# A change to a kernel

A Trainium2 kernel in Tile. Each change is traced through the code before it is run; then its result is given, and at the end why.

## The inputs

From the reference program:

~~~python
D_MODEL = 1024
BATCH = 1
SEQ = 1024
DEPTH = 1
EPS = 1e-6
POOL_WINDOWS = (2, 4, 8, 16)
N_POOL_GROUPS = len(POOL_WINDOWS)
POOL_WIDTH = D_MODEL // 2
POOL_GC = POOL_WIDTH // N_POOL_GROUPS
HEAD_DIM = 64
N_Q_HEADS = (D_MODEL // 2) // HEAD_DIM
N_KV_HEADS = 2
GROUP = N_Q_HEADS // N_KV_HEADS
ATTN_WIDTH = N_Q_HEADS * HEAD_DIM
KV_WIDTH = N_KV_HEADS * HEAD_DIM
WINDOW = 128
BLOCK = 128
NEG_INF = -1e30
ROPE_THETA = 500000.0
ROT_DIM = HEAD_DIM // 4
N_BRANCHES = 2
GATE_WIDTH = N_BRANCHES * D_MODEL
IN_SPLITS = (POOL_WIDTH, POOL_WIDTH + ATTN_WIDTH, POOL_WIDTH + ATTN_WIDTH + KV_WIDTH,
             POOL_WIDTH + ATTN_WIDTH + 2 * KV_WIDTH)
IN_WIDTH = POOL_WIDTH + ATTN_WIDTH + 2 * KV_WIDTH + GATE_WIDTH
D_FF = 4 * D_MODEL
kernel_name = "hybrid_pool_swa_sink_gated_block"
_drawn_inputs = setup_inputs
def setup_inputs(seed: int = 0) -> dict:
    key = jax.random.key(seed)
    ks = jax.random.split(key, 16)
    nrm = jax.random.normal
    f32 = jnp.float32
    def gain(k):
        return 1.0 + 0.1 * nrm(k, (DEPTH, D_MODEL), f32)
    return {
        "x": nrm(ks[0], (BATCH, SEQ, D_MODEL), f32),
        "g_mix_pre": gain(ks[1]),
        "w_in": nrm(ks[2], (DEPTH, D_MODEL, IN_WIDTH), f32) * D_MODEL ** -0.5,
        "b_in": 0.02 * nrm(ks[3], (DEPTH, IN_WIDTH), f32),
        "w_pool": nrm(ks[4], (DEPTH, N_POOL_GROUPS, POOL_GC, POOL_GC), f32) * POOL_GC ** -0.5,
        "pool_scale": 1.0 + 0.1 * nrm(ks[5], (DEPTH, POOL_WIDTH), f32),
        "attn_sinks": 0.5 * nrm(ks[6], (DEPTH, N_Q_HEADS), f32),
        "w_branch_pool": nrm(ks[7], (DEPTH, POOL_WIDTH, D_MODEL), f32) * POOL_WIDTH ** -0.5,
        "w_branch_attn": nrm(ks[8], (DEPTH, ATTN_WIDTH, D_MODEL), f32) * ATTN_WIDTH ** -0.5,
        "w_out": nrm(ks[9], (DEPTH, D_MODEL, D_MODEL), f32) * D_MODEL ** -0.5,
        "g_mix_post": gain(ks[10]),
        "g_mlp_pre": gain(ks[11]),
        "w_up": nrm(ks[12], (DEPTH, D_MODEL, D_FF), f32) * D_MODEL ** -0.5,
        "w_down": nrm(ks[13], (DEPTH, D_FF, D_MODEL), f32) * D_FF ** -0.5,
        "g_mlp_post": gain(ks[14]),
    }
def setup_inputs(seed=0):
    import zlib
    import numpy as np
    out = dict(_drawn_inputs(seed))
    spreads = {}
    factors = {'b_in': 3.3, 'attn_sinks': 8.0}
    for name, (base, spread) in spreads.items():
        noise = np.random.default_rng([zlib.crc32(name.encode()), seed]).standard_normal(out[name].shape)
        drawn = base * np.exp(spread * noise) if base else spread * noise
        out[name] = __import__('jax').numpy.asarray(drawn.astype(out[name].dtype))
    for name, factor in factors.items():
        out[name] = (out[name] * factor).astype(out[name].dtype)
    return out
~~~

## The kernel

This version passes the check below. Parts that the changes do not touch are left out, as marked.

~~~python
import numpy as np
from contextlib import ExitStack
import concourse.bass as bass
import concourse.tile as tile
from concourse import mybir
from concourse._compat import with_exitstack
F32 = mybir.dt.float32
F32R = mybir.dt.float32r
AF = mybir.ActivationFunctionType
ALU = mybir.AluOpType
AX = mybir.AxisListType
P = 128
S = 1024
D = 1024
NT = S // P
NK = D // P
EPS = 1e-6
NEG = -1e30
WINDOWS = (2, 4, 8, 16)
NH = 8
HD = 64
ROT = 16
THETA = 500000.0
F = 4096
NF = F // P
HEAD_ORDER = (0, 4, 1, 5, 2, 6, 3, 7)
PASSES = ((0, 0), (0, 1), (1, 0))
C_ID = 0
C_MASK = C_ID + P
C_COS = C_MASK + 2 * P
C_SIN = C_COS + NT * 8
C_CNT = C_SIN + NT * 8
C_N = C_CNT + 16
V_G = 0
V_BU = V_G + 8
V_BG = V_BU + 4
V_PS = V_BG + 16
V_GM = V_PS + 4
V_N = V_GM + 8
@with_exitstack
def block_kernel(ctx: ExitStack, tc, xt, x, consts, vecs, sinks, b_qkv, g_post, g_mlp_post,
                 w_qkv, w_u, w_g, w_pool, w_bp, w_ba, w_o, w_up, w_dn, x1_dram, spill, y_dram, wbp_dram, f_dram, r_dram, out):
    nc = tc.nc
    act, dve, pool, pe = nc.scalar, nc.vector, nc.gpsimd, nc.tensor
    cp = ctx.enter_context(tc.tile_pool(name="cp", bufs=1))
    bcp = ctx.enter_context(tc.tile_pool(name="bcp", bufs=2))
    st = ctx.enter_context(tc.tile_pool(name="st", bufs=3))
    wp = ctx.enter_context(tc.tile_pool(name="wp", bufs=6))
    sp = ctx.enter_context(tc.tile_pool(name="sp", bufs=3))
    psa_pool = tc.tile_pool(name="psa", bufs=1, space=bass.MemoryType.PSUM)
    psum = {"pool": psa_pool.__enter__(), "bufs": {"sc": 1, "at": 3, "mm": 3}}
    z_dram, u_dram = (spill[i:j] for i, j in ((0, 16), (16, 20)))
    sum_dram = [[spill[i] for i in rows] for rows in ((20,), (21,), (22, 28), (23, 29, 30, 31))]
    t_dram = {n: spill[24 + i].rearrange("p (k n) -> p k n", n=512)
              for i, n in enumerate(("T1", "T3", "T2", "T4"))}
    cnt = [0]
    def nm(s):
        cnt[0] += 1
        return f"{s}_{cnt[0]}"
    def stage(shape):
        return st.tile([P] + shape, F32, tag="st", name=nm("st"))
    def wslot(shape):
        return wp.tile([P] + shape, F32R, tag="wh", name=nm("wh"))
    yp_pool = tc.tile_pool(name="yy", bufs=4, side="right")
    yy = yp_pool.__enter__()
    ga_ = ctx.enter_context(tc.tile_pool(name="ga", bufs=6))
    ap_pool = tc.tile_pool(name="ap", bufs=1)
    ap_ = ap_pool.__enter__()
    def at(tag, bufs, shape, dt=F32):
        return ap_.tile([P] + shape, dt, tag=tag, name=nm(tag), bufs=bufs)
    def bank(tag, shape=None):
        return psum["pool"].tile([P] + (shape or [512]), F32, tag=tag, name=nm(tag), bufs=psum["bufs"][tag])
    def small(n=8, tag="sm"):
        return sp.tile([P, n], F32, tag=tag, name=nm(tag))
    def flat(t):
        return t.rearrange("p a b -> p (a b)")
    def f32(ap):
        return ap.bitcast(F32)
    def split(hi, lo, src, eng=dve, first=None):
        if first is None:
            act.copy(hi, src)
        else:
            first.tensor_copy(hi, src)
        eng.tensor_tensor(lo, src, f32(hi), ALU.subtract)
    def rsqrt(out_r, sums, n):
        s = small()
        act.activation(s[:, :n], sums, AF.Sqrt, scale=1.0 / D, bias=eps)
        ms = small()
        dve.tensor_scalar(ms[:, :n], sums, 1.0 / D, EPS, ALU.mult, ALU.add)
# ... lines 90 to 99 left out
    ROOT_D = D ** -0.5
# ... lines 101 to 119 left out
    cst = cp.tile([P, C_N], F32, name="cst")
    vec = cp.tile([P, V_N], F32, name="vec")
    ssq = cp.tile([P, NT], F32, name="ssq")
    ms1 = cp.tile([P, NT], F32, name="ms1")
    eps_y = cp.tile([P, NT], F32, name="eps_y")
    cp.tile([P, 40], F32, name="room")
    snk = cp.tile([P, NH], F32, name="snk")
    nsnk = cp.tile([P, NH], F32, name="nsnk")
    r1 = cp.tile([P, NT], F32, name="r1")
    eps = cp.tile([P, 1], F32, name="eps")
    dve.memset(eps, EPS)
    pad = sp.tile([P, 32], F32, name="pad", bufs=1)
# ... lines 132 to 134 left out
    warm = small(1, "warm")
    act.activation(warm, eps, AF.Identity)
    ident = cst[:, C_ID:C_ID + P]
    from_prev = cst[:, C_MASK:C_MASK + P].bitcast(mybir.dt.uint32)
    own_t = cst[:, C_MASK + P:C_MASK + 2 * P]
    neg = pad[:, :1]
    def bcast(src, n):
        t = bcp.tile([P, 1024], F32, tag="bc", name=nm("bc"))
        nc.sync.dma_start(t[:, :n], src.unsqueeze(0).broadcast_to([P, n]))
        return t
    xpool = tc.tile_pool(name="xp", bufs=16, side="right", reuse_waits="tile")
# ... lines 146 to 148 left out
    zeros = xp.tile([P, 2, 512], F32R, tag="x", name="zeros")
    dve.memset(f32(zeros[:, 0, :]), 0.0)
    def mm_q(n, k, bq):
        for j, (xh, h) in enumerate(PASSES):
            pe.matmul(bq, xs_[k][n // 4][:, xh, n % 4 * P:(n % 4 + 1) * P], wq[k][:, h, :],
                      start=k == 0 and j == 0, stop=k == NK - 1 and j == 2)
    def bkv_of(n):
        return bkv[n // 2 * 2][:, n % 2, :] if n < 4 else bkv[n][:, 0, :]
    def mm_kv(n, k, joint=False):
        for j, (xh, h) in enumerate(PASSES):
            pe.matmul(bkv_of(n), xs_[k][n // 4][:, xh, n % 4 * P:(n % 4 + 1) * P],
                      wkv[k // 2][:, h, k % 2, :], start=k == 0 and j == 0 and not (joint and n % 2),
                      stop=k == NK - 1 and j == 2 and not (joint and n % 2 == 0))
# ... lines 162 to 167 left out
    def token_square(n):
        t = at("s8", 3, [D])
        nc.sync.dma_start(t, x[n])
        act.activation(t, t, AF.Square, accum_out=ssq[:, n:n + 1])
    def cast_x(t, xs, gk, c, o):
        d = slice(c.start - o, c.stop - o)
        act.activation(t[:, 0, d], xs[:, c], AF.Identity, scale=gk)
        dve.scalar_tensor_tensor(t[:, 1, d], xs[:, c], gk, f32(t[:, 0, d]), ALU.mult, ALU.subtract)
    QUARTER, FIRST, SECOND = slice(0, 128), slice(0, 512), slice(512, 1024)
    REST = slice(128, 512)
    owed_x = []
    for k in range(NK):
# ... lines 180 to 192 left out
        if k < 2:
            owed_x.append((k, xs))
        elif k == 2:
            for k_, x_ in owed_x:
                nc.sync.dma_start(x_[:, SECOND], xt[k_][:, SECOND])
        halves_ = [xp.tile([P, 2, 512], F32R, tag="x", name=nm("x")) for _ in range(2)]
        gk = vec[:, V_G + k:V_G + k + 1]
        q = wslot([2, 512]) if k < 6 else ga_.tile([P, 2, 512], F32R, tag="ga", name=nm("wq"))
        if k % 2 == 0:
            wkv.append(ga_.tile([P, 2, 2, 256], F32R, tag="ga", name=nm("wkv")))
        kv = wkv[-1]
        xs_.append(halves_)
        if k == 0:
            split(q[:, 0, :], q[:, 1, :], ws[:, :512])
# ... lines 207 to 218 left out
        if k >= 2:
            token_square(k - 2)
        wq.append(q)
        for n in range(4):
            mm_q(n, k, bq[n])
# ... lines 224 to 236 left out
    def pre_qkv(n):
        tf = yy.tile([P, 1024], F32, tag="y", name=nm("y")) if n in (2, 3) else at("qkv", 3, [1024])
# ... lines 239 to 247 left out
        b = sp.tile([P, 10, 2, 8], F32, tag="rb", name=nm("rb"), bufs=1)
# ... lines 249 to 254 left out
    def split_v(src, tag, bufs):
        t = at(tag, bufs, [2, 2, HD], F32R)
        split(t[:, :, 0, :], t[:, :, 1, :], src, pool, pool)
        return t.rearrange("p a l d -> p a (l d)")
# ... lines 259 to 283 left out
    SCALE = HD ** -0.5
    def wide(ap):
        return ap.unsqueeze(1).unsqueeze(1).broadcast_to([P, 2, 2, P])
# ... lines 287 to 304 left out
    def score_prev(n, g):
        s4, other = prev.pop((n, g))
        dve.copy_predicated(s4, wide(from_prev), other)
    def softmax_max(n):
        s8 = scores[n].rearrange("p a b k -> p (a b) k")
        nmx, es, den = (sp.tile([P, NH], F32, tag=t, name=nm(t)) for t in ("nmx", "es", "den"))
        dve.tensor_reduce(nmx, s8, AX.X, ALU.max)
        dve.scalar_tensor_tensor(nmx, nmx, -SCALE, nsnk, ALU.mult, ALU.min)
        dve.tensor_tensor(es, snk, nmx, ALU.add)
        soft[n] = s8, nmx, es, den
    def softmax_exp(n, heads):
        s8, nmx, es, den = soft[n]
        if heads[0] == 0:
            act.activation(es, es, AF.Exp)
        for h in heads:
            act.activation(s8[:, h], s8[:, h], AF.Exp, scale=SCALE, bias=nmx[:, h:h + 1], accum_out=den[:, h:h + 1])
    def softmax_scale(n):
        s8, nmx, es, den = soft.pop(n)
        dve.tensor_tensor(den, den, es, ALU.add)
        dve.reciprocal(den, den)
        dve.tensor_tensor(s8, s8, den.unsqueeze(2).broadcast_to([P, NH, P]), ALU.mult)
    probs = {}
    def attend_t(n):
        s8 = scores.pop(n)
        pt = [at("s4", 4, [NH, P], F32R) for _ in range(2)]
        for kv in range(2):
            b = bank("at", [4, P])
            for m in range(4):
                pe.transpose(b[:, m], s8[:, kv, m], ident)
            split(*(t[:, 4 * kv:4 * kv + 4] for t in pt), b)
        probs[n] = pt, None
    def attend_own(n):
        if n:
            pt = probs[n][0]
            pc = [at("s4", 4, [NH, P], F32R) for _ in range(2)]
            for t, s in zip(pc, pt):
                dve.tensor_tensor(t, f32(s), own_t.unsqueeze(1).broadcast_to([P, NH, P]), ALU.mult)
            probs[n] = pt, pc
    def attend_v(n):
        pt, pc = probs.pop(n)
        yt = yy.tile([P, 2, 4, P], F32, tag="y", name=nm("yt"))
# ... lines 346 to 357 left out
    rb = bcp.tile([P, 1024], F32, tag="bc", name="rb_all")
    def make_rb():
        nc.sync.dma_start(r_dram.rearrange("n p -> p n"), r1)
        nc.sync.dma_start(rb, r_dram.rearrange("n p -> (n p)").unsqueeze(0).broadcast_to([P, S]))
    def load_w(src, shape):
        ws = stage(shape)
        nc.sync.dma_start(ws, src)
        hi, lo = wslot(shape), wslot(shape)
        split(hi, lo, ws)
        return hi, lo
    def mm_fm(bs, whi, wlo, rhs, nk):
        for k in range(nk):
            for th in range(2):
                for hl in range(2):
                    pe.matmul(bs[th], whi[:, k, :], rhs(k, hl, th), start=k == 0 and hl == 0, stop=False)
            for th in range(2):
                pe.matmul(bs[th], wlo[:, k, :], rhs(k, 0, th), start=False, stop=k == nk - 1)
    def xr(k, hl, th):
        return xs_[k][th][:, hl, :]
    OPERAND = {1: "B11", 2: "B21", 3: "B22", 4: "T4", 5: "T1", 6: "T2", 7: "T3"}
    class Pairs:
        def __init__(self, src, big, result, close_first, close0, close1):
            self.src, self.big, self.result = src, big, result
            self.close_first, self.close0, self.close1 = close_first, close0, close1
            self.X = {n: [None] * 4 for n in OPERAND.values()}
            self.raw, self.w, self.sums, self.f0, self.b1 = {}, {}, {}, {}, {}
        def sum_tile(self, p):
            return ga_.tile([P, 2, 4, P], F32, tag="ga", name=nm("ws"))
        def load(self, f, t=None):
            t = stage([NK, P]) if t is None else t
            nc.sync.dma_start(t, self.src[f])
            self.raw[f] = t
        def operand(self, p, i):
            r0, r1_ = self.raw[2 * p], self.raw.get(2 * p + 1)
            if i in (5, 6, 3):
                if p not in self.sums:
                    self.sums[p] = self.sum_tile(p)
                    dve.tensor_tensor(self.sums[p][:, 0], r1_[:, :4], r1_[:, 4:], ALU.add)
                src, s2 = self.sums[p][:, 0], self.sums[p][:, 1]
                if i == 6:
                    dve.tensor_tensor(s2, src, r0[:, :4], ALU.subtract)
                    src = s2
                elif i == 3:
                    src = r0[:, 4:]
                    dve.tensor_tensor(src, src, s2, ALU.subtract)
            elif i == 7:
                src = r0[:, :4]
                dve.tensor_tensor(src, r0[:, :4], r1_[:, :4], ALU.subtract)
            else:
                src = r0[:, :4] if i == 1 else r0[:, 4:] if i == 2 else r1_[:, 4:]
            t = self.big([2, 4, P]) if i in (5, 6, 7) and p else wslot([2, 4, P])
            split(t[:, 0], t[:, 1], src)
            self.w[p, i] = t
        def prepare(self, p):
            self.load(2 * p)
            self.operand(p, 1)
            self.operand(p, 2)
        def mm(self, b, p, i, kts=range(4), after=False):
            w, xo = self.w[p, i], self.X[OPERAND[i]]
            for kt in kts:
                for j, (wh, xh) in enumerate(PASSES):
                    pe.matmul(b, w[:, wh, kt, :], xo[kt][:, xh, :], start=not after and kt == 0 and j == 0,
                              stop=kt == 3 and j == 2, skip_group_check=after)
        def m1(self, p, b, f=None):
            self.b1[p] = b
            self.mm(b, p, 1)
            self.f0[p] = self.result() if f is None else f
            act.copy(self.f0[p][:, 512:], b)
        def m2(self, p):
            b = self.b1.pop(p)
            self.mm(b, p, 2, after=True)
            self.close_first(self.f0[p][:, :512], b)
        def rest(self, p, f1, b6, b7, b5, done=(), side=lambda: None, b4=None):
            f0 = self.f0.pop(p)
            u2 = f0[:, 512:]
# ... lines 433 to 461 left out
    def flush(todo):
        while todo:
            todo.pop(0)()
    def ar(shape):
        return ga_.tile([P] + shape, F32R, tag="ga", name=nm("ar"))
    def load_u(gi):
        ws = stage([NK, P])
        nc.sync.dma_start(ws, w_u[gi])
        def parts():
            wu[gi] = wslot([NK, P]), wslot([NK, P])
            split(*wu[gi], ws)
        between[1].append(parts)
    def load_wb(gi):
        ws = stage([D])
        nc.sync.dma_start(ws, w_bp[gi])
        def parts():
            hi, lo = wb[gi] = wslot([D]), wslot([D])
            sc = vec[:, V_PS + gi:V_PS + gi + 1]
            act.activation(hi, ws, AF.Identity, scale=sc)
            dve.scalar_tensor_tensor(lo, ws, sc, f32(hi), ALU.mult, ALU.subtract)
        between[0].append(parts)
    def shifted(gi, i):
        src = sum_dram[gi][i - 1] if i else u_dram[gi]
        pool.dma_start(sum_dram[gi][i][:, 1 << i:], src[:, :S - (1 << i)], accum_op=ALU.add)
    def u_half(gi, th):
        if th == 0:
            ut[gi] = ga_.tile([P, S], F32, tag="ga", name=nm("u"))
# ... lines 489 to 505 left out
    def wb_half(gi, dj):
        if dj == 0:
            wt[gi] = ga_.tile([P, D], F32, tag="ga", name=nm("wt"))
# ... lines 509 to 514 left out
        def out():
            act.copy(t[:, sl], b)
            if dj == 1:
                nc.sync.dma_start(wbp_dram[:, :, gi, :].rearrange("m c n -> c m n"),
                                  t.rearrange("c (m n) -> c m n", n=P))
        between[dj].append(out)
    ut, wt, wpts, held = {}, {}, [], [False]
    def others():
        for n in range(4, NT):
# ... lines 524 to 536 left out
            if n == 4:
                late.append(lambda: pre_qkv(4))
            else:
                pre_qkv(n)
        wps = stage([4, P])
        nc.sync.dma_start(wps, w_pool)
        between[0].append(lambda: split(wpt[:, 0], wpt[:, 1], wps))
        wpt = bcp.tile([P, 2, 4, P], F32R, tag="bc", name="wpt")
        wpts.append(wpt)
        for gi in (3, 2, 1, 0):
            load_wb(gi)
            if gi:
                load_u(gi - 1)
            yield from u_half(gi, 0)
            for g, i in {2: ((3, 0),), 1: ((3, 1), (2, 0)), 0: ((3, 2), (2, 1), (1, 0))}.get(gi, ()):
                shifted(g, i)
            if gi < 3:
                yield from wb_half(gi + 1, 1)
            yield from u_half(gi, 1)
            for g, i in {2: ((3, 1),), 1: ((3, 2), (2, 1)), 0: ((3, 3),)}.get(gi, ()):
                nc.sync.dma_start(sum_dram[g][i], sum_dram[g][i - 1], max_dma_last_dim=4096)
            yield from wb_half(gi, 0)
        yield from wb_half(0, 1)
    def release():
        held[0] = False
        while len(held) > 1:
            flush(between[held.pop()])
    stream = others()
    owed = [0.0]
    def fill(t):
        owed[0] += t
        while owed[0] > 0:
            c = next(stream, None)
            if c is None:
                owed[0] = 0.0
                return
            owed[0] -= c
    def pool_in(gi, u, t):
        w, bias, step = WINDOWS[gi], vec[:, V_BU + gi:V_BU + gi + 1], 1 << len(sum_dram[gi])
        act.activation(u, u, AF.Identity, bias=bias)
        while step < w:
            n = y_place()
            dve.tensor_tensor(n[:, step:], t[:, step:], t[:, :S - step], ALU.add)
            dve.tensor_copy(n[:, :step], t[:, :step])
            t, step = n, 2 * step
        edge = t[:, :w - 1]
        dve.scalar_tensor_tensor(edge, edge, float(w), cst[:, C_CNT:C_CNT + w - 1], ALU.mult, ALU.mult)
        act.activation(t, t, AF.Identity, bias=bias, scale=1.0 / w)
        dve.tensor_tensor(u, t, u, ALU.subtract)
    def y_place():
        return flat(yy.tile([P, 2, 512], F32, tag="y", name=nm("t")))
    def gate_first(f, b):
        dve.tensor_tensor(f, b, rb[:, :512], ALU.mult)
    def gate_close(m, f):
        act.activation(f, f, AF.Sigmoid, bias=vec[:, V_BG + m:V_BG + m + 1])
        nc.scalar.dma_start(z_dram[m], f)
    def gate_close0(m, f):
        dve.tensor_tensor(f[:, 512:], f[:, 512:], rb[:, 512:], ALU.mult)
        gate_close(m, f)
    def gate_close1(m, f):
        dve.tensor_tensor(f, f, rb, ALU.mult)
        gate_close(m, f)
    def gate_result():
        return flat(yy.tile([P, 2, 512], F32, tag="y", name=nm("z")))
    gt = Pairs(w_g, ar, gate_result, gate_first, gate_close0, gate_close1)
    raw_x = {}
    def load_x(kt, place):
        for k in (kt, 4 + kt):
            t = place()
            nc.sync.dma_start(t, xt[k])
            raw_x.setdefault(kt, []).append(t)
    def build_gate(kt, place):
        ab = raw_x.pop(kt)
        act.activation(ab[0], ab[0], AF.Identity, scale=vec[:, V_G + kt:V_G + kt + 1])
        gb = vec[:, V_G + 4 + kt:V_G + 5 + kt]
        a0, a1, b0, b1 = (t[:, th * 512:(th + 1) * 512] for t in ab for th in range(2))
# ... lines 613 to 616 left out
        yield
        for name, src in (("T2", b1), ("T1", a0), ("T3", a1), ("T4", b0)):
            t = place()
            split(t[:, 0, :], t[:, 1, :], src)
            gt.X[name][kt] = t
        yield
    for kt in range(4):
        for n, (k, th) in (("B11", (kt, 0)), ("B21", (4 + kt, 0)), ("B22", (4 + kt, 1))):
            gt.X[n][kt] = xs_[k][th]
    LOW, HIGH = range(4), range(4, 8)
    with tc.manual_schedule(engines={mybir.EngineType.PE, mybir.EngineType.DVE, mybir.EngineType.Activation}):
# ... lines 628 to 658 left out
        for n in range(NT):
# ... lines 660 to 683 left out
            if n == 6:
                load_x(0, lambda: at("qkv", 3, [S]))
            elif n == 7:
                gt.prepare(0)
# ... lines 688 to 696 left out
        load_x(1, lambda: ga_.tile([P, S], F32, tag="ga", name=nm("xr")))
        for _ in build_gate(0, lambda: xp.tile([P, 2, 512], F32R, tag="x", name=nm("T"))):
# ... lines 699 to 701 left out
    psum["pool"] = ctx.enter_context(tc.tile_pool(name="ps", bufs=4, space=bass.MemoryType.PSUM,
                                                reuse_waits="tile"))
    psum["bufs"] = {"at": 4, "mm": 4}
    gp_pool = tc.tile_pool(name="gp", bufs=17, reuse_waits="tile")
    gp = gp_pool.__enter__()
    def g32(shape):
        return gp.tile([P] + shape, F32, tag="g", name=nm("g"))
    def gr(shape):
        return gp.tile([P] + shape, F32R, tag="g", name=nm("gr"))
    def negate(names, kh, th):
        t = bcp.tile([P, 2, 512], F32, tag="bc", name=nm("neg"))
        nc.sync.dma_start(t, y_dram[th][:, 2 * kh:2 * kh + 2])
        act.activation(t, t, AF.Identity, scale=-1.0)
        for name in names:
            pool.dma_start(t_dram[name], t)
    def add(name, src):
        pool.dma_start(t_dram[name], src, accum_op=ALU.add, max_dma_last_dim=4096)
    def quad_sums(part):
        if part == 0:
            negate(("T1", "T3"), 0, 1)
            add("T3", y_dram[1][:, 2:4])
            add("T1", y_dram[0][:, 0:2])
        else:
            negate(("T4",), 1, 0)
            pool.dma_start(t_dram["T2"], t_dram["T3"], max_dma_last_dim=4096)
            add("T2", y_dram[0][:, 0:2])
            add("T4", t_dram["T2"])
    NG0, NHELD = 8, 6
    def first(p):
        gt.m1(p, bank("mm"), g32([S]) if 2 <= p < NHELD else None)
    def second(p):
        gt.m2(p)
        if p >= NHELD:
            nc.scalar.dma_start(z_dram[2 * p], gt.f0.pop(p))
    def later_builds():
        for kt in (1, 2, 3):
            yield from build_gate(kt, lambda: gr([2, 512]))
    with tc.manual_schedule(engines={mybir.EngineType.PE, mybir.EngineType.DVE, mybir.EngineType.Activation,
                                     mybir.EngineType.SP}):
        builds = later_builds()
        gt.load(6)
        gt.load(8)
        load_x(2, lambda: g32([S]))
        first(0)
        first(1)
        for p in range(NG0):
# ... lines 748 to 760 left out
            if p == 1:
                load_x(3, lambda: ga_.tile([P, S], F32, tag="ga", name=nm("xr")))
            if p + 5 < NG0:
                gt.load(2 * p + 10)
            elif p < 5:
                gt.load(p - 3)
            elif p == 6:
                gt.load(2)
                gt.load(3, g32([NK, P]))
    shifted(3, 3)
    shifted(0, 0)
    def x32(shape):
        return xp.tile([P] + shape, F32, tag="x", name=nm("q"))
    def x_place(shape):
        return xp.tile([P] + shape, F32R, tag="x", name=nm("wo"))
    def b32(shape):
        return bcp.tile([P] + shape, F32, tag="bc", name=nm("ws"))
    class Halves:
        PRODUCT = {1: ("A11", "B11"), 2: ("A12", "B21"), 3: ("S4", "B22"), 4: ("A22", "T4"),
                   5: ("S1", "T1"), 6: ("S2", "T2"), 7: ("S3", "T3")}
        def __init__(self, w, quad, base):
            self.w, self.quad, self.base = w, quad, base
            self.raw, self.ops, self.wraw, self.wops, self.tmp, self.x = {}, {}, {}, {}, {}, {}
        def load(self, name):
            q = {"B11": (0, 0), "B21": (1, 0), "B22": (1, 1)}.get(name)
            self.raw[name] = x32([2, 512])
            nc.sync.dma_start(self.raw[name], self.quad(*q) if q else t_dram[name])
        def split(self, name, place):
            raw, (hi, lo) = self.raw.pop(name), (place([2, 512]), place([2, 512]))
            self.ops[name] = hi, lo
            if name in ("T1", "T4"):
                act.activation(hi, raw, AF.Identity, scale=-1.0)
                dve.scalar_tensor_tensor(lo, raw, -1.0, f32(hi), ALU.mult, ALU.subtract)
            else:
                split(hi, lo, raw)
        def load_w(self, p):
            r = stage([2, 4, P])
            nc.sync.dma_start(r, self.w[2 * p:2 * p + 2].rearrange("m p k n -> p m k n"))
            self.wraw[p] = r
        def weights(self, p):
            r = self.wraw.pop(p)
            a11, a12, a21, a22 = (r[:, m, 2 * k:2 * k + 2] for m in range(2) for k in range(2))
            t = b32([4, 2, P])
            dve.tensor_tensor(t[:, 0], a21, a22, ALU.add)
            dve.tensor_tensor(a21, a11, a21, ALU.subtract)
            dve.tensor_tensor(t[:, 1], t[:, 0], a11, ALU.subtract)
            dve.tensor_tensor(t[:, 2], a12, t[:, 1], ALU.subtract)
            rh, rl = wslot([4, 2, P]), wslot([4, 2, P])
            sh, sl = ar([3, 2, P]), ar([3, 2, P])
            def splits():
                split(rh, rl, r.rearrange("p m (h k) n -> p (m h) k n", h=2))
                split(sh, sl, t[:, :3])
            self.wops[p] = {n: (h[:, i], l[:, i]) for n, h, l, i in (
                ("A11", rh, rl, 0), ("A12", rh, rl, 1), ("S3", rh, rl, 2), ("A22", rh, rl, 3),
                ("S1", sh, sl, 0), ("S2", sh, sl, 1), ("S4", sh, sl, 2))}
            return splits
        def mm(self, b, p, i, after=False):
            wn, xn = self.PRODUCT[i]
            w, xo = self.wops[p][wn], self.ops[xn]
            for kt in range(2):
                for j, (wh, xh) in enumerate(PASSES):
                    pe.matmul(b, w[wh][:, kt, :], xo[xh][:, kt, :], start=not after and kt == 0 and j == 0,
                              stop=kt == 1 and j == 2, skip_group_check=after)
        def bank(self, p):
            return bank("at" if p % 2 == 0 else "mm")
        def first(self, p):
            z = zg[self.base, p]
            x, t = self.bank(p), g32([2, 512])
            self.x[p], self.tmp[p] = x, t
            self.mm(x, p, 1)
            act.copy(t[:, 0], x)
            b = self.bank(p)
            self.mm(b, p, 2)
            dve.tensor_tensor(t[:, 1], t[:, 0], b, ALU.add)
            dve.tensor_tensor(z[0][:, 0], z[0][:, 0], t[:, 1], ALU.mult)
        def rest(self, p, sides, between):
            z, x, t, t2 = zg[self.base, p], self.x.pop(p), self.tmp.pop(p), g32([2, 512])
            y = self.bank(p)
            self.mm(y, p, 5)
# ... lines 840 to 854 left out
            dve.tensor_tensor(z[0][:, 1], z[0][:, 1], x, ALU.mult)
    ba = Halves(w_ba, lambda kh, th: y_dram[th][:, 2 * kh:2 * kh + 2], 8)
    zg, ysp, dif = {}, {}, {}
    def gate_pair(base, j):
        zg[base, j] = [g32([2, 512]) for _ in range(2)]
        for th, t in enumerate(zg[base, j]):
            nc.sync.dma_start(t, z_dram[base + 2 * j:base + 2 * j + 2, :, th * 512:(th + 1) * 512]
                              .rearrange("m p n -> p m n"))
    def branch(w, rhs, base, m):
        if m % 2 == 0:
            gate_pair(base, m // 2)
        z = zg[base, m // 2]
        whi, wlo = load_w(w, [4, P])
        bs = [bank("mm"), bank("mm")]
        mm_fm(bs, whi, wlo, rhs, 4)
        for th in range(2):
            dve.tensor_tensor(z[th][:, m % 2], z[th][:, m % 2], bs[th], ALU.mult)
    def pool_load(gi):
        dif[gi] = [yy.tile([P, S], F32, tag="y", name=nm("d")) for _ in range(2)]
        for t, src in zip(dif[gi], (u_dram[gi], sum_dram[gi][-1])):
            nc.sync.dma_start(t, src)
    def pool_split(gi):
        hi = xp.tile([P, S], F32R, tag="x", name=nm("yphi"))
        lo = xp.tile([P, S], F32R, tag="x", name=nm("yplo"))
        u, t = dif.pop(gi)
        pool_in(gi, u, t)
        split(hi, lo, u)
        ysp[gi] = hi, lo
    W_Q = {(a, b): w_o[4 * b:4 * b + 4, :, 512 * a:512 * a + 512] for a in range(2) for b in range(2)}
    def wo_load(quad, place, behind=None):
        ts = [place([2, 512]) for _ in range(2)]
        for t in ts if behind else ():
            pool.tensor_copy(t[:, 0, :1], behind[:, 0, :1])
        for j, t in enumerate(ts):
            nc.sync.dma_start(t, W_Q[quad][2 * j:2 * j + 2].rearrange("k p n -> p k n"))
        return ts
    def wo_add(ts, quad):
        for j, t in enumerate(ts):
            pool.dma_start(t, W_Q[quad][2 * j:2 * j + 2].rearrange("k p n -> p k n"), accum_op=ALU.add)
    def a32(shape):
        return ga_.tile([P] + shape, F32, tag="ga", name=nm("s1"))
    def bc32(shape):
        return bcp.tile([P] + shape, F32, tag="bc", name=nm("s3"))
    def xq32():
        return flat(x32([2, 512]))
    def nothing():
        pass
    PAIR = (6, 7, 5, 4, 3)
    with tc.manual_schedule(engines={mybir.EngineType.SP, mybir.EngineType.Pool}):
        extra = {(0, 2): lambda: quad_sums(0), (1, 0): lambda: quad_sums(1),
                 (4, 2): lambda: w_todo.append(ba.weights(0)),
                 (5, 1): lambda: ba.load("B11"), (5, 3): lambda: ba.load("B21"),
                 (5, 4): lambda: (ba.load("B22"), ba.split("B11", x_place)),
                 (6, 0): lambda: (ba.load("T1"), ba.split("B21", x_place)),
                 (6, 2): lambda: (ba.load("T2"), ba.split("B22", gr)),
                 (6, 4): lambda: w_todo.pop()(),
                 (7, 0): lambda: ba.split("T1", x_place),
                 (7, 1): lambda: w_todo.append(ba.weights(1)),
                 (7, 2): lambda: (ba.load("T3"), ba.split("T2", gr)),
                 (7, 3): lambda: (ba.load("T4"), ba.split("T3", gr))}
        w_todo = []
        for i in (5, 4, 3):
            gt.operand(0, i)
        for p in range(8):
            if NHELD <= p + 1 < 8:
                gt.f0[p + 1] = gate_result()
                nc.sync.dma_start(gt.f0[p + 1], z_dram[2 * p + 2])
            if p + 2 < 8:
                gt.load(2 * p + 4)
                gt.load(2 * p + 5, None if p in (0, 2) else g32([NK, P]))
            if p == 4:
                ba.load_w(0)
            elif p == 6:
                ba.load_w(1)
            elif p == 7:
                gate_pair(8, 0)
            order, steps = iter(PAIR), iter(range(9))
            def side():
                k = next(steps)
                if p < 7:
                    i = next(order, None)
                    if i:
                        gt.operand(p + 1, i)
                extra.get((p, k), nothing)()
            tag = "at" if p % 2 == 0 else "mm"
            gt.rest(p, gate_result(), bank(tag), bank(tag), bank(tag), side=side, b4=None if p else bank("mm"))
        ba.load_w(2)
        ba.first(0)
        gate_pair(8, 1)
        w_todo.pop()()
        ba.first(1)
        ba.split("T4", x_place)
        def w_next(p):
            if p + 2 < 4:
                w_todo.append(ba.weights(p + 2))
        def w_split(p):
            if w_todo:
                w_todo.pop()()
        for p in range(4):
            if p < 1:
                ba.load_w(p + 3)
            if p < 2:
                gate_pair(8, p + 2)
# ... lines 958 to 960 left out
            elif p == 3:
                wo_add(sums, (1, 1))
            ba.rest(p, (nothing if p < 0 else lambda: w_next(p), nothing, lambda: w_split(p),
                        lambda: pool_split(p) if p < 3 else None),
                    (lambda: ba.first(p + 2)) if p < 2 else nothing)
    gop, wop = {}, {}
    def split_pairs(srcs, place, behind=None):
        ops = [(place([2, 512]), place([2, 512])) for _ in srcs]
        for hi, _ in ops if behind else ():
            pool.tensor_copy(hi[:, 0, :1], behind[:, 0, :1])
        for (hi, lo), t in zip(ops, srcs):
            split(hi, lo, t)
        return ops
    def merge(j):
        for z, zp in zip(zg[8, j], zg.pop((0, j))):
            dve.tensor_tensor(z, z, zp, ALU.add)
    def merged(kh, th):
        return [zg[8, 2 * kh + j][th] for j in range(2)]
    def pooled(m, ks):
        if m not in pw:
# ... lines 981 to 999 left out
    for m in range(8):
# ... lines 1001 to 1006 left out
        for th in range(2):
# ... lines 1008 to 1013 left out
        if m == 0:
            wop[1] = split_pairs(wo_load((0, 0), stage), x_place)
        elif m == 2:
            wop[5] = split_pairs(sums, x_place, zg[0, 1][1])
            wo_add(sums, (0, 0))
        elif m in (4, 6):
            j = m // 2 - 2
            gop.setdefault(1, []).extend(split_pairs(b11[j:j + 1], gr))
            dve.tensor_tensor(b11[j], b11[j], b12[j], ALU.subtract)
    gop[5] = split_pairs(b11, ar)
    xpool.__exit__(None, None, None)
    xqpool = tc.tile_pool(name="xq", bufs=4, side="right", reuse_waits="tile")
    xq = xqpool.__enter__()
    opool = tc.tile_pool(name="wo", bufs=12, side="right", reuse_waits="tile")
    wo = opool.__enter__()
    def o_place(shape):
        return wo.tile([P] + shape, F32R, tag="wo", name=nm("wo"))
    def xq_tile(shape, dt=F32R, name="x1"):
        return xq.tile([P] + shape, dt, tag="x1", name=nm(name))
    def yy_tile(shape, dt=F32R, name="x1"):
        return yy.tile([P] + shape, dt, tag="y", name=nm(name))
    def mean_sq(src_halves, junk_halves):
        a = small(2, "sq")
        for i in range(2):
            act.activation(junk_halves[i], src_halves[i], AF.Square, scale=ROOT_D, accum_out=a[:, i:i + 1])
        b = small()[:, :1]
        dve.tensor_scalar(b, a[:, 0:1], EPS, None, ALU.add)
        r = small(1, "rr")
        rsqrt_sum(r, a[:, 1:2], b)
        return r
    def halves(t):
        return t[:, :512], t[:, 512:]
    hs = [None] * NT
    def wo_mm(i, bs, after=False, blocks=()):
        for t in range(4):
            for kt in range(4):
                for j, (gh, wh) in enumerate(PASSES):
                    pe.matmul(bs[t], gop[i][kt // 2][gh][:, kt % 2, t * P:(t + 1) * P], wop[i][kt // 2][wh][:, kt % 2],
                              start=not after and kt == 0 and j == 0, stop=kt == 3 and j == 2, skip_group_check=after)
                if (t, kt) in blocks:
                    build_first(*blocks[t, kt])
            yield t
    def out_post(n, second):
        t = hs[n]
        src = t[:, :512], second
        xs = stage([D])
        nc.sync.dma_start(xs, x[n])
        r = mean_sq(src, (junk_o, junk_o))
        for dj in range(2):
            sl = slice(dj * 512, (dj + 1) * 512)
            dve.scalar_tensor_tensor(t[:, sl], src[dj], r, gpost_b[:, sl], ALU.mult, ALU.mult)
        dve.tensor_tensor(xs, xs, t, ALU.add)
        nc.sync.dma_start(x1_dram[n], xs)
        act.activation(t, xs, AF.Identity, scale=r1[:, n:n + 1])
    def square_x1(n):
        t = stage([D])
        nc.sync.dma_start(t, x1_dram[n])
        act.activation(t, t, AF.Square, scale=ROOT_D, accum_out=ms1[:, n:n + 1])
    def close_eps():
        dve.tensor_scalar(ms1, ms1, EPS, None, ALU.add)
        dve.tensor_tensor(eps_y, r1, r1, ALU.mult)
        dve.tensor_tensor(eps_y, eps_y, ms1, ALU.mult)
        dve.tensor_tensor(eps_y, eps_y, eps_y, ALU.mult)
        dve.tensor_scalar(eps_y, eps_y, EPS, None, ALU.mult)
    def gain(k):
        return vec[:, V_GM + k:V_GM + k + 1]
    def split_gain(t, src, k):
        act.activation(t[:, 0, :], src, AF.Identity, scale=gain(k))
        dve.scalar_tensor_tensor(t[:, 1, :], src, gain(k), f32(t[:, 0, :]), ALU.mult, ALU.subtract)
    raw = [None] * 4
    def tr_block(th, k, tag="at"):
        b = bank(tag, [4, P])
        for i in range(4):
            pe.transpose(b[:, i, :], hs[4 * th + i][:, k * P:(k + 1) * P], ident)
        return flat(b)
    def build_first(kt, h):
        if h == 0:
            raw[kt] = ga_.tile([P, 2, 512], F32, tag="ga", name=nm("raw"))
        k = 4 * h + kt
        b = tr_block(0, k, "at" if h else "mm")
        t = gr([2, 512])
        split_gain(t, b, k)
        act.activation(raw[kt][:, h, :], b, AF.Identity, scale=gain(k))
        X["B21" if h else "B11"][kt] = t
    def build_second(kt):
        b12, b22 = tr_block(1, kt), tr_block(1, 4 + kt)
# ... lines 1100 to 1102 left out
        act.activation(t3, b12, AF.Identity, scale=gain(kt))
# ... lines 1104 to 1111 left out
    def second_parts(kt, parts):
        for name, src in parts:
            t = (xq_tile([2, 512], name=name) if kt == 0 else
                 fp.tile([P, 2, 512], F32R, tag="T", name=nm(name)))
            split(t[:, 0, :], t[:, 1, :], src)
            X[name][kt] = t
    def build_third(kt):
        second_parts(kt, (("T1", raw[kt][:, 0, :]), ("T4", raw[kt][:, 1, :])))
    def up_close_first(f, b):
        act.activation(f, b, AF.Relu)
    f_odd = {}
    def up_close0(m, f):
        act.activation(f[:, 512:], f[:, 512:], AF.Relu)
        act.activation(f, f, AF.Square)
        def store():
            g = f_odd.pop(m + 1)
            t = g32([2, 512])
            s4 = bcp.tile([P, 1024], F32, tag="bc", name=nm("s4"))[:, :512]
# ... lines 1130 to 1140 left out
    def flush():
        while stores:
            stores.pop()()
    def up_close1(m, f):
        act.activation(f, f, AF.Relu)
        act.activation(f, f, AF.Square)
        f_odd[m] = f
        nc.scalar.dma_start(f_dram[m // 2][:, 2:4, :], f.rearrange("p (a b) -> p a b", b=512))
    def up_big(shape):
        return yy_tile(shape, name="wx")
    class UpPairs(Pairs):
        def sum_tile(self, p):
            return bcp.tile([P, 2, 4, P], F32, tag="bc", name="ws_first") if p == 0 else super().sum_tile(p)
    up = UpPairs(w_up, up_big, lambda: g32([S]), up_close_first, up_close0, up_close1)
    X = up.X
# ... lines 1156 to 1176 left out
    junk_o = bcp.tile([P, 1024], F32, tag="bc", name="junk_o")[:, :512]
# ... lines 1178 to 1205 left out
    fpool = tc.tile_pool(name="fp", bufs=12, side="right", reuse_waits="tile")
    fp = fpool.__enter__()
    NP = NF // 2
    NF0 = 7
    A_OF = {1: 0, 7: 1, 2: 2, 4: 3, 5: 4, 6: 5, 3: 6}
    B_OF = {"B11": (0, 0), "B12": (0, 1), "B21": (1, 0), "B22": (1, 1)}
    NS = NF // 4
# ... lines 1213 to 1215 left out
    def f_block(c, s_):
        return f_rows[s_, c]
    def w_block(name, s_):
        h, dj = B_OF[name]
        return w_rows[s_, h][:, :, dj * 512:(dj + 1) * 512]
    for p in range(3, NF0):
        up.load(2 * p, fp.tile([P, NK, P], F32, tag="T", name=nm("wr")))
# ... lines 1223 to 1227 left out
    def first_kt(kt):
        up.mm(b6, 0, 6, (kt,))
        up.mm(b7, 0, 7, (kt,))
# ... lines 1231 to 1265 left out
    def load_pair(p):
        up.load(2 * p)
        up.load(2 * p + 1, g32([NK, P]))
    load_pair(1)
    up.rest(0, bcp.tile([P, S], F32, tag="bc", name="f1_first"), b6, b7, bank("at"), done=(6, 7),
# ... lines 1271 to 1303 left out
    rpool = tc.tile_pool(name="rp", bufs=24, side="right", reuse_waits="tile")
    rp = rpool.__enter__()
    dl = ctx.enter_context(tc.tile_pool(name="dl", bufs=16, reuse_waits="tile"))
    def acc4(name):
        return [dl.tile([P, 512], F32, tag="acc", name=nm(name), bufs=16) for _ in range(4)]
    def raw_tile():
        return dl.tile([P, 2, 512], F32, tag="raw", name=nm("raw"), bufs=4)
    sq = sp.tile([P, 2, NT], F32, tag="fsq", name="fsq", bufs=1)
    rr = sp.tile([P, NT], F32, tag="frr", name="frr", bufs=1)
    junk = dl.tile([P, 512], F32, tag="junk", name="junk", bufs=1)
    res, xf = {}, {}
    def resident(name, s_):
        t = rp.tile([P, 2, 512], F32, tag="w", name=nm(name))
        nc.sync.dma_start(t, w_block(name, s_))
        res[name, s_] = t
    def streamed(name, s_):
        t = raw_tile()
        nc.sync.dma_start(t, w_block(name, s_))
        return t
# ... lines 1323 to 1336 left out
                dve.tensor_tensor(wt, res["B12", s_], wt, ALU.subtract)
# ... lines 1338 to 1344 left out
                dve.tensor_tensor(wt, res["B22", s_], wt, ALU.subtract)
            elif i == 7:
                wt = res["B12", s_]
                dve.tensor_tensor(wt, res["B22", s_], wt, ALU.subtract)
            else:
                wt = streamed("B21", s_)
                dve.tensor_tensor(wt, wt, res["B11", s_], ALU.subtract)
# ... lines 1352 to 1356 left out
    def down_mm(i, s_, bs, after, order):
        for s2, k2, t in order:
            fo, wo_ = opers[i, s2]
            for j, (fh, wh) in enumerate(PASSES):
                pe.matmul(bs[t], fo[fh][:, k2, t * P:(t + 1) * P], wo_[wh][:, k2, :],
                          start=not after and s2 == 0 and k2 == 0 and j == 0,
                          stop=s2 == NS - 1 and k2 == 1 and j == 2, skip_group_check=after)
    def fin_sq(n, dj, v):
        act.activation(junk, v, AF.Square, scale=ROOT_D, accum_out=sq[:, dj, n:n + 1])
    def fin_gain(dj, o, v):
        dve.tensor_tensor(o, v, gfin_b[:, dj * 512:(dj + 1) * 512], ALU.mult)
    def fin_half(n, dj, v):
        fin_sq(n, dj, v)
        fin_gain(dj, v, v)
    def load_x1(n):
        t = rp.tile([P, 2, 512], F32, tag="w", name=nm("xf"))
        nc.sync.dma_start(flat(t), x1_dram[n])
        xf[n] = t
    def add_eps(ns, dj):
        dve.tensor_tensor(sq[:, dj, ns], sq[:, dj, ns], eps_y[:, ns], ALU.add)
    def fin_out(n, hv):
        for dj in (1, 0):
            o = xf[n][:, dj, :]
            dve.scalar_tensor_tensor(o, hv[dj][n % 4], rr[:, n:n + 1], o, ALU.mult, ALU.add)
            (nc.scalar if dj and n == NT - 1 else nc.sync).dma_start(out[n][:, dj * 512:(dj + 1) * 512], o)
    PRODUCTS = (1, 5, 6, 3, 7, 2, 4)
    LATE = 3
# ... lines 1384 to 1386 left out
    AHEAD = 2
# ... lines 1388 to 1444 left out
    def fm(w, nm_):
        kk = w.shape[0] // P
        return c(w.reshape(kk, P, nm_, P).transpose(2, 1, 0, 3))
# ... lines 1448 to 1483 left out
def kernel(**inputs):
# ... lines 1485 to 1488 left out
    for name, arr in _layout(inputs):
        arrays[f"in_{name}_dram"] = np.ascontiguousarray(arr)
        args.append(nc.dram_tensor(f"in_{name}_dram", arr.shape, F32, kind="ExternalInput").ap())
    x1 = nc.dram_tensor("x1_dram", (NT, P, D), F32, kind="Internal").ap()
    spill = nc.dram_tensor("spill_dram", (32, P, S), F32, kind="Internal").ap()
    yd = nc.dram_tensor("y_dram", (2, P, 4, 512), F32, kind="Internal").ap()
    wbp = nc.dram_tensor("wbp_dram", (8, P, 4, P), F32, kind="Internal").ap()
    fd = nc.dram_tensor("f_dram", (NF // 2, P, 7, 512), F32, kind="Internal").ap()
    rd = nc.dram_tensor("r_dram", (NT, P), F32, kind="Internal").ap()
    out = nc.dram_tensor("out_0_dram", (NT, P, D), F32, kind="ExternalOutput").ap()
# ... lines 1499 to 1503 left out
~~~

## The check

Each version is built for the chip and then run in the instruction-level simulator with its race detector on. The run must end, and the outputs must be finite and agree with the reference within bounds. A version can fail by a data race, a semaphore race, a deadlock, NaN or inf, wrong values, a read of memory that it has not written, or a refusal by the build. The simulator fills memory that was never written with NaN and refuses most reads of bytes that still belong to an earlier tile. Tile gives a tile its slot at its first write; tiles of one tag take their slots in the order in which the code first writes them, while other ready work may be reordered; a deadlock over slots is found when the kernel is built.

## Change 1, to the kernel above

~~~diff
--- before.py
+++ after.py
@@ -51,8 +51,6 @@
     psum = {"pool": psa_pool.__enter__(), "bufs": {"sc": 1, "at": 3, "mm": 3}}
     z_dram, u_dram = (spill[i:j] for i, j in ((0, 16), (16, 20)))
     sum_dram = [[spill[i] for i in rows] for rows in ((20,), (21,), (22, 28), (23, 29, 30, 31))]
-    t_dram = {n: spill[24 + i].rearrange("p (k n) -> p k n", n=512)
-              for i, n in enumerate(("T1", "T3", "T2", "T4"))}
     cnt = [0]
     def nm(s):
         cnt[0] += 1
@@ -708,24 +706,6 @@
         return gp.tile([P] + shape, F32, tag="g", name=nm("g"))
     def gr(shape):
         return gp.tile([P] + shape, F32R, tag="g", name=nm("gr"))
-    def negate(names, kh, th):
-        t = bcp.tile([P, 2, 512], F32, tag="bc", name=nm("neg"))
-        nc.sync.dma_start(t, y_dram[th][:, 2 * kh:2 * kh + 2])
-        act.activation(t, t, AF.Identity, scale=-1.0)
-        for name in names:
-            pool.dma_start(t_dram[name], t)
-    def add(name, src):
-        pool.dma_start(t_dram[name], src, accum_op=ALU.add, max_dma_last_dim=4096)
-    def quad_sums(part):
-        if part == 0:
-            negate(("T1", "T3"), 0, 1)
-            add("T3", y_dram[1][:, 2:4])
-            add("T1", y_dram[0][:, 0:2])
-        else:
-            negate(("T4",), 1, 0)
-            pool.dma_start(t_dram["T2"], t_dram["T3"], max_dma_last_dim=4096)
-            add("T2", y_dram[0][:, 0:2])
-            add("T4", t_dram["T2"])
     NG0, NHELD = 8, 6
     def first(p):
         gt.m1(p, bank("mm"), g32([S]) if 2 <= p < NHELD else None)
@@ -782,17 +762,18 @@
             self.w, self.quad, self.base = w, quad, base
             self.raw, self.ops, self.wraw, self.wops, self.tmp, self.x = {}, {}, {}, {}, {}, {}
         def load(self, name):
-            q = {"B11": (0, 0), "B21": (1, 0), "B22": (1, 1)}.get(name)
+            q = {"B11": (0, 0), "B12": (0, 1), "B21": (1, 0), "B22": (1, 1)}[name]
             self.raw[name] = x32([2, 512])
-            nc.sync.dma_start(self.raw[name], self.quad(*q) if q else t_dram[name])
+            nc.sync.dma_start(self.raw[name], self.quad(*q))
+        def combine(self, name, x, y, op, place):
+            t = self.raw[place]
+            dve.tensor_tensor(t, self.raw[x], self.raw[y], op)
+            del self.raw[place]
+            self.raw[name] = t
         def split(self, name, place):
-            raw, (hi, lo) = self.raw.pop(name), (place([2, 512]), place([2, 512]))
+            raw, (hi, lo) = self.raw[name], (place([2, 512]), place([2, 512]))
             self.ops[name] = hi, lo
-            if name in ("T1", "T4"):
-                act.activation(hi, raw, AF.Identity, scale=-1.0)
-                dve.scalar_tensor_tensor(lo, raw, -1.0, f32(hi), ALU.mult, ALU.subtract)
-            else:
-                split(hi, lo, raw)
+            split(hi, lo, raw)
         def load_w(self, p):
             r = stage([2, 4, P])
             nc.sync.dma_start(r, self.w[2 * p:2 * p + 2].rearrange("m p k n -> p m k n"))
@@ -901,17 +882,18 @@
         pass
     PAIR = (6, 7, 5, 4, 3)
     with tc.manual_schedule(engines={mybir.EngineType.SP, mybir.EngineType.Pool}):
-        extra = {(0, 2): lambda: quad_sums(0), (1, 0): lambda: quad_sums(1),
-                 (4, 2): lambda: w_todo.append(ba.weights(0)),
-                 (5, 1): lambda: ba.load("B11"), (5, 3): lambda: ba.load("B21"),
-                 (5, 4): lambda: (ba.load("B22"), ba.split("B11", x_place)),
-                 (6, 0): lambda: (ba.load("T1"), ba.split("B21", x_place)),
-                 (6, 2): lambda: (ba.load("T2"), ba.split("B22", gr)),
-                 (6, 4): lambda: w_todo.pop()(),
-                 (7, 0): lambda: ba.split("T1", x_place),
-                 (7, 1): lambda: w_todo.append(ba.weights(1)),
-                 (7, 2): lambda: (ba.load("T3"), ba.split("T2", gr)),
-                 (7, 3): lambda: (ba.load("T4"), ba.split("T3", gr))}
+        extra = {(4, 2): lambda: w_todo.append(ba.weights(0)),
+                 (5, 1): lambda: ba.load("B11"), (5, 2): lambda: ba.load("B12"), (5, 3): lambda: ba.load("B22"),
+                 (5, 4): lambda: (ba.load("B21"), ba.split("B11", x_place)),
+                 (6, 0): lambda: ba.combine("T1", "B12", "B11", ALU.subtract, "B11"),
+                 (6, 1): lambda: ba.split("B22", gr),
+                 (6, 2): lambda: ba.combine("T3", "B22", "B12", ALU.subtract, "B12"),
+                 (6, 3): lambda: ba.combine("T2", "B22", "T1", ALU.subtract, "B22"),
+                 (6, 4): lambda: (w_todo.pop()(), ba.split("B21", x_place)),
+                 (7, 0): lambda: ba.combine("T4", "B21", "T2", ALU.subtract, "B21"),
+                 (7, 1): lambda: (w_todo.append(ba.weights(1)), ba.split("T2", gr)),
+                 (7, 2): lambda: ba.split("T1", x_place),
+                 (7, 3): lambda: ba.split("T3", gr)}
         w_todo = []
         for i in (5, 4, 3):
             gt.operand(0, i)
~~~

### Trace

1. Hunks in order.
 - Hunk 1: drops `t_dram`, the view of `spill[24..27]`.
 - Hunk 2: drops `negate`, `add` and `quad_sums`. Gone are two "bc" tiles, their SP loads, their ACT negations and the Pool DMAs into `t_dram`, accumulating ones included.
 - Hunk 3: `Halves.load` gains "B12" and reads only `self.quad`. New `combine` is a DVE `tensor_tensor` in place on a raw x tile. `split` no longer pops the raw or negates T1 and T4.
 - Hunk 4: new `extra` table. It makes four loads instead of seven and four combines, and moves the splits. Tags touched are "x" (16 slots) and "g" (17 slots).

2. Are any removed names still used? `quad_sums` was called from the two deleted `extra` entries, and `t_dram` was read by the old `load`. No other printed line names them. The rows in `sum_dram` are 20 to 23 and 28 to 31, so rows 24 to 27 simply go unused. Several regions are not printed, and nothing printed points there.

3. The algebra. `quad(kh, th)` is `y_dram[th][:, 2*kh:2*kh+2]`, so B11=(0,0), B12=(0,1), B21=(1,0), B22=(1,1).
 - Old: `negate(("T1","T3"),0,1)` stores -B12. Adding B11 gives T1 = B11-B12, and the split negates it to B12-B11. T3 = B22-B12. T2 = T3+B11. T4 = T2-B21, negated in the split to B21-T2.
 - New: T1 = B12-B11; T3 = B22-B12; T2 = B22-T1 = B22-B12+B11; T4 = B21-T2.
 - All four signs match, and the dropped negation in `split` matches the new direct signs. `PRODUCT` is untouched.

4. Does any in-place combine destroy an operand still needed? Trace order:
 - (5,1) B11, (5,2) B12, (5,3) B22, (5,4) B21 loaded and B11 split.
 - (6,0) T1 overwrites B11, whose split was at (5,4).
 - (6,1) B22 split.
 - (6,2) T3 overwrites B12; its other reader, T1, came at (6,0).
 - (6,3) T2 reads B22 and T1, then overwrites B22. The split at (6,1) and T3 at (6,2) are earlier.
 - (6,4) B21 split.
 - (7,0) T4 reads B21 and T2, overwriting B21.
 - (7,1) T2 split, (7,2) T1 split, (7,3) T3 split, then `ba.split("T4", x_place)` after `ba.first(0)`.
 Every write follows the last reader of the old value in trace order, and Tile's read and write tracking orders ACT's `hi` copy against DVE's overwrite.

5. Are the dictionary keys present? `combine` reads `raw[place]`, `raw[x]`, `raw[y]`, deletes `place` and inserts `name`. After (6,0) the keys are T1, B12, B22, B21. After (6,2): T1, T3, B22, B21. After (6,3): T1, T3, T2, B21. After (7,0): T1, T3, T2, T4. Each later `split` name is present. Keeping entries in `raw` is only a Python reference: a tile's release depends on its accessors.

6. Do all the step keys fire? `side` takes `next(steps)` from `range(9)`. The old table already relied on (5,4), (6,4) and (7,3), and steps count up from 0, so (5,2), (6,1) and (6,3) occur too. The body of `rest` is left out, but the counter fixes this.

7. Operand legality. `dve.tensor_tensor(t, raw[x], raw[y], op)` takes [128, 2, 512] fp32 SBUF operands of equal shape, all starting at partition 0. Output equal to an input is exact overlap. The Trainium skill's VectorE page gives `tensor_tensor` no 2-port mode, so the split-half overlap hazard it describes for 2x_2P does not arise.

8. Slots of "x". Who holds the 16? `gt.X` uses `xs_[k][0]` for k=0..7 (B11, B21) and `xs_[4+kt][1]` (B22): 12 tiles. `build_gate(0, ...)` adds T1 to T4 for kt=0: 16. B11 and B21 are read by `m1` and `m2`, whose printed calls are in `first` and `second`, before this block. Eight slots are therefore free by p=5, barring unseen x tiles.
 - (5,1) to (5,4): four raws plus two B11 operands, 6.
 - (6,4): two B21 operands, 8.
 - (7,1): the T2 split is the last reader of the former B22 raw, 7.
 - (7,2): the T1 split wants two, 9. One is missing.

9. Is that shortage a deadlock? T1's `lo` must read T1's raw, so that raw cannot supply the slot. The other holders include gate T2[0], read by product 6, T3[0], read by product 7, and so on; rest(7) is their last user. Product 6 of p=7 needs `operand(7, 6)`, made at (6,0), and a "mm" bank. Neither depends on `ba`'s T1 split. The block manually schedules only SP and Pool, so PE, ACT and DVE may continue with ready work. Rest(7)'s product 6 frees a slot and the wait ends. Where each `side` call sits inside `rest` is not printed, so the exact wait length is unknown. The later T4 split takes two more after rest(7) has been traced, when all eight gate slots drain.

10. Slots of "g". Twelve are gate T tiles for kt=1..3, leaving 5. By p=6 the `f0` tiles of 2..5 are finishing and raw 15 is the remaining g raw. B22 operands at (6,1) take 2, `gate_pair(8, 0)` takes 2, and raw 15's last operand is prepared during p=6. T2's operands at (7,1) then meet one free slot. The second comes from T2[kt], kt=1..3, after product 6 of p=7. T3 at (7,3) uses others of those. T2's split moved from (7,2) to (7,1), but the release it awaits is again independent of it.

11. Does SP, in fixed order, stall in a cycle? Its new loads at (5,1) to (5,4) need four of the eight free x slots, and all precede the p=6 work. At p=7 it no longer carries T3 and T4 loads, so no SP load waits on a late x release. The removed Pool DMAs wrote only `t_dram`, which has no reader left.

12. "bc" slots: the two negated tiles vanish. `rb` holds one slot through the gate closes. `weights(0)` at (4,2) takes the slot after `wpt`, and its splits run at (6,4), before `weights(1)` writes at (7,1). `w_todo` is appended and popped in the same order as before, so the right closure is popped.

13. B12's bytes: `y_dram[1][:, 0:2]` was the source of `negate(("T1","T3"),0,1)`, so the new read addresses the region the old one did. The writer sits in the left-out part of `attend_v`, earlier in trace order; Tile tracks the dependency.

14. Weighing: the algebra and ordering close fully. The riskiest new access is T1's `lo` write at (7,2), which needs a ninth x slot. It is closed by gate product 6 of p=7, whose inputs come from `gt.operand(p + 1, i)` at p=6. The remaining doubt is slot order around the unprinted `rest`. The forecast is a pass.

Verdict before the run: it passes the check (chance of passing: 82 in 100).

### Result

The version passed the check. It also gave the right result on a Trainium2 chip.

## Why change 1 passed

A near version deadlocked:

~~~text
DeadlockException: Deadlock detected!
Tile g_533_3324 (needed by I-3326, InstDMACopy from kernel.py::842) is waiting for a slot of tag 'g' of pool 'gp' (bufs=17); all of that tag's slots are held by g_487_3084, g_488_3085, g_508_3205, g_509_3206, g_511_3214, g_516_3237, g_517_3238, g_530_3299, g_532_3323, gr_480_3015, gr_481_3016, gr_498_3128, gr_499_3129, gr_500_3145, gr_501_3146, gr_502_3162, gr_503_3163.
Tile wh_563_3518 (needed by I-3519, InstTensorCopy from kernel.py::79) is waiting for a slot of tag 'wh' of pool 'wp' (bufs=6); all of that tag's slots are held by wh_494_3124, wh_495_3125, wh_523_3259, wh_524_3260, wh_539_3345, wh_540_3346.
[cut]
~~~

From that version to this one:

~~~diff
--- before.py
+++ after.py
@@ -892,6 +892,6 @@
                  (6, 4): lambda: (w_todo.pop()(), ba.split("B21", x_place)),
                  (7, 0): lambda: ba.combine("T4", "B21", "T2", ALU.subtract, "B21"),
-                 (7, 1): lambda: (w_todo.append(ba.weights(1)), ba.split("T1", gr)),
-                 (7, 2): lambda: ba.split("T2", gr),
+                 (7, 1): lambda: (w_todo.append(ba.weights(1)), ba.split("T2", gr)),
+                 (7, 2): lambda: ba.split("T1", x_place),
                  (7, 3): lambda: ba.split("T3", gr)}
         w_todo = []
~~~

The tight place is tag "g", `bufs=17`, in the `ba` phase after the gate pairs. Each operand split with `gr` keeps two slots until the last `ba.rest`, and all eight `gate_pair` tiles of base 8 stay live.

In the near version B22, T1, T2 and T3 all used `gr`. By name order the holders are 8 `gr_` tiles; `g_487`/`g_488`, `g_508`/`g_509`, `g_516`/`g_517` and `g_532` from `gate_pair`; and `g_511` and `g_530`, likely the `tmp` tiles of `ba.first(1)` and `ba.first(2)`. That is 8+7+2 = 17. `g_533`, likely the second tile of `gate_pair(8, 3)`, finds no slot. The `t2` of `ba.rest(1)` is first written after it in code order, so the work that would free `g_511` likely cannot run: a cycle. The wait for `wh_563` is likely a consequence.

Here `ba.split("T1", x_place)` puts T1 in tag "x". At `g_533` the holders are 6+7+2 = 15; `g_533` makes 16 and `t2` makes 17, just fitting. The passing kernel before the change also had T1 in `x_place`. The deciding rule, slots granted in first-write order with a build-time deadlock check, comes from the section "The check" above; the message shows that the deadlock was found over the slots of tag "g".

The combines hold too: each overwrites a raw only after its last earlier reader.

The trace in hindsight. The forecast was right. Steps 3 to 5 carried it on values: algebra, overwrite order and dictionary keys all recount correctly. 

The g-slot risk was only partly closed. Step 10 stops at (7,3) and never counts `gate_pair(8, 1)` to `gate_pair(8, 3)` with the `tmp` tiles and `t2`, where the near version filled all 17. Step 11 likewise follows SP through x loads only. Step 14 names the x slot of T1 as riskiest; the message concerns g.

Steps 9 and 10 rested on the left-out body of `rest`, step 13 on left-out `attend_v`, and step 12's slot after `wpt` was a guess. The pass settles their doubts about a slot deadlock in this build; the chip run separately gave the right result.

To carry over. When a change moves split operands between pools, count each tag's live tiles through the last product that reads those operands, including later gate loads and temporaries, in first-write order. Counting only up to the splits misses the peak.
